# A change to a kernel

A Trainium2 kernel in Tile for eight cores. Each change is traced through the code before it is run; then its result is given, and at the end why.

## The inputs

From the reference program:

~~~python
D_MODEL = 1024
BATCH = 1
SEQ = 512
DEPTH = 1
HEAD_DIM = 64
N_HEADS = D_MODEL // HEAD_DIM
ML_HEADS = N_HEADS // 4
FOX_HEADS = (N_HEADS - ML_HEADS) // 2
MOBA_HEADS = N_HEADS - ML_HEADS - FOX_HEADS
FOX_W = FOX_HEADS * HEAD_DIM
ML_W = ML_HEADS * HEAD_DIM
MOBA_W = MOBA_HEADS * HEAD_DIM
Q_BLOCK = 128
ML_CHUNK = 64
ML_CONV = 4
MOBA_BLOCK = 256
MOBA_TOPK = 3
ALIBI_MAX = 8.0
D_FF = ((8 * D_MODEL // 3 + 255) // 256) * 256
EPS = 1e-6
SPLIT_SIZES = (FOX_W, FOX_W, FOX_W, FOX_HEADS,
               ML_W, ML_W, ML_W, ML_HEADS, ML_HEADS, ML_W,
               MOBA_W, MOBA_W, MOBA_W)
IN_COLS = sum(SPLIT_SIZES)
kernel_name = 'hybrid_fox_mlstm_moba_block'
_drawn_inputs = setup_float32
def setup_float32(seed: int = 0) -> dict:
    key = jax.random.key(0)
    ks = jax.random.split(key, 22)
    n = jax.random.normal
    f32 = jnp.float32
    return {
        'x': n(ks[0], (BATCH, SEQ, D_MODEL), f32),
        'c': n(ks[1], (BATCH, D_MODEL), f32),
        'w_ada': n(ks[2], (DEPTH, D_MODEL, 6 * D_MODEL), f32) * (0.5 * D_MODEL ** -0.5),
        'b_ada': n(ks[3], (DEPTH, 6 * D_MODEL), f32) * 0.01,
        'norm1_g': 1.0 + 0.02 * n(ks[4], (DEPTH, D_MODEL), f32),
        'norm2_g': 1.0 + 0.02 * n(ks[5], (DEPTH, D_MODEL), f32),
        'w_in': n(ks[6], (DEPTH, D_MODEL, IN_COLS), f32) * D_MODEL ** -0.5,
        'fox_f_bias': 2.0 + 0.1 * n(ks[7], (DEPTH, FOX_HEADS), f32),
        'fox_q_g': 1.0 + 0.02 * n(ks[8], (DEPTH, HEAD_DIM), f32),
        'fox_k_g': 1.0 + 0.02 * n(ks[9], (DEPTH, HEAD_DIM), f32),
        'ml_conv_w': n(ks[10], (DEPTH, ML_CONV, 2 * ML_W), f32) * ML_CONV ** -0.5,
        'ml_conv_b': 0.01 * n(ks[11], (DEPTH, 2 * ML_W), f32),
        'ml_i_bias': 0.1 * n(ks[12], (DEPTH, ML_HEADS), f32),
        'ml_f_bias': 3.0 + 0.1 * n(ks[13], (DEPTH, ML_HEADS), f32),
        'ml_h_g': 1.0 + 0.02 * n(ks[14], (DEPTH, ML_W), f32),
        'moba_q_g': 1.0 + 0.02 * n(ks[15], (DEPTH, HEAD_DIM), f32),
        'moba_k_g': 1.0 + 0.02 * n(ks[16], (DEPTH, HEAD_DIM), f32),
        'w_out': n(ks[17], (DEPTH, D_MODEL, D_MODEL), f32) * D_MODEL ** -0.5,
        'w_gate_up': n(ks[18], (DEPTH, D_MODEL, 2 * D_FF), f32) * D_MODEL ** -0.5,
        'w_down': n(ks[19], (DEPTH, D_FF, D_MODEL), f32) * D_FF ** -0.5,
    }
def setup_float32(seed=0):
    import zlib
    import numpy as np
    out = dict(_drawn_inputs(seed))
    spreads = {}
    factors = {'b_ada': 5.728,
     'norm1_g': 8.0,
     'norm2_g': 8.0,
     'fox_f_bias': 8.0,
     'fox_q_g': 8.0,
     'fox_k_g': 8.0,
     'ml_conv_b': 64.0,
     'ml_i_bias': 64.0,
     'ml_f_bias': 8.0,
     'ml_h_g': 51.671,
     'moba_q_g': 8.0,
     'moba_k_g': 8.0}
    for name, (base, spread) in spreads.items():
        noise = np.random.default_rng([zlib.crc32(name.encode()), seed]).standard_normal(out[name].shape)
        drawn = base * np.exp(spread * noise) if base else spread * noise
        out[name] = __import__('jax').numpy.asarray(drawn.astype(out[name].dtype))
    for name, factor in factors.items():
        out[name] = (out[name] * factor).astype(out[name].dtype)
    return out
def setup_inputs():
    return {k: jnp.asarray(v).astype(jnp.bfloat16) for k, v in setup_float32(0).items()}
~~~

## The kernel

This version passes the check below. Parts that the changes do not touch are left out, as marked.

~~~python
import numpy as np
import ml_dtypes
from concourse import mybir
import concourse.bass as bass
BF = mybir.dt.bfloat16
F = mybir.dt.float32
H = mybir.dt.float16
A = mybir.AluOpType
ACT = mybir.ActivationFunctionType
X = mybir.AxisListType.X
EN = mybir.EngineType
G = [list(range(8))]
CORES = ("core_a", "core_b", "hbm")
EPS = 1e-6
NEG = -1e30
def input_shard_spec():
    return {
        "w_ada": (None, CORES, None),
        "c": (None, CORES),
        "x": (None, CORES, None),
    }
def _const_tables():
# ... lines 23 to 41 left out
def kernel(tc, ins, outs):
    nc = tc.nc
    out = outs[0]
    pe, ve, ac, po, sp = nc.tensor, nc.vector, nc.scalar, nc.gpsimd, nc.sync
# ... lines 46 to 52 left out
    def gate(d, on):
        tc.add_manual_dep(d.ins, on.ins.name, sync_dep, reason="load held behind an exchange")
    def exchange(*sends):
        with tc.collective(replica_groups=G, shared_outs=[o for _, o, _ in sends], sems=len(sends)) as cc:
            incs = []
            for sem, (kind, o, i) in zip(cc.sems, sends):
                pat = {"repeat": "R p f -> S p R f"} if kind == "gather" else {"rearrange": "R p S f -> S p R f"}
                incs.append(cc.remote_dma_broadcast_einops(o, i, remote_sem=sem, **pat))
            for sem, inc, (_, o, _) in zip(cc.sems, incs, sends):
                cc.wait_inc(sem, inc, acquire=[o])
    with tc.sbuf_pool(name="sb", bufs=1) as sb, tc.psum_pool(name="ps", bufs=1) as pp, \
            tc.manual_schedule(engines={EN.PE, EN.DVE, EN.Activation, EN.Pool, EN.SP}):
        def bank(i, shape, dt, name):
            return pp.tile(shape, dt, tag=f"b{i}", name=name)
        def T(shape, dt, name):
            return sb.tile(shape, dt, name=name)
# ... lines 69 to 76 left out
        ac.dma_start(out=xo[64:128, :], in_=ins["x"][0][:, 512:1024])
# ... lines 78 to 89 left out
        wq = T([128, 8, 512], BF, "wq")
        wg = T([128, 8, 6], BF, "wg")
# ... lines 92 to 96 left out
        ct = T([128, 10], F, "ct")
# ... lines 98 to 115 left out
        ve.memset(zf[:], 0.0)
        def warm(n, bk, name):
            wb = bank(bk, [128, 512], F, name)
            for _ in range(n):
                pe.matmul(wb[:], wrm[:, 0:128], wrm[:], start=True, stop=True)
        junk = T([128, 512], BF, "junk")
        ss = T([128, 1], F, "ss")
        ac.activation(out=junk[:], in_=xo[:], func=ACT.Square, accum_out=ss[:])
        small = bank(7, [128, 512], F, "small0")
        pe.matmul(small[:, 0:1], pair_f[:], ss[:], start=True, stop=True)
        sce = T([128, 1], F, "sce")
        ac.activation(out=sce[:], in_=ccol[:], func=ACT.Exp, scale=-1.0)
        rr = T([128, 1], F, "rr")
        ac.activation(out=rr[:], in_=small[:, 0:1], func=ACT.Ln, scale=1.0 / 1024, bias=epsc[:])
        ac.activation(out=rr[:], in_=rr[:], func=ACT.Exp, scale=-0.5)
        sc1p = T([128, 1], F, "sc1p")
        ve.tensor_scalar(out=sc1p[:], in0=sce[:], scalar1=1.0, scalar2=None, op0=A.add)
        scr = T([128, 1], F, "scr")
        ve.reciprocal(out=scr[:], in_=sc1p[:])
        sct = T([128, 1], BF, "sct")
        ve.tensor_tensor(out=sct[:], in0=ccol[:], in1=scr[:], op=A.mult)
        ident_h = T([128, 128], H, "ident_h")
        ve.tensor_copy(out=ident_h[:], in_=ident)
        xn = T([128, 512], H, "xn")
        ve.tensor_scalar(out=xn[:], in0=xo[:], scalar1=rr[:], scalar2=None, op0=A.mult)
        xT = bank(1, [128, 4, 128], H, "xT")
        for j in range(4):
            pe.transpose(xT[:, j, :], xn[:, j * 128:(j + 1) * 128], ident_h[:])
        ms1 = T([128, 16], F, "ms1")
        for j in range(16):
            pe.matmul(small[:, 16 + j:17 + j], wada[:, j * 128:(j + 1) * 128], sct[:], start=True, stop=True)
        xs = T([128, 4, 128], H, "xs")
        ve.tensor_copy(out=xs[:, 0:2, :], in_=xT[:, 0:2, :])
        ve.tensor_copy(out=ms1[:], in_=small[:, 16:32])
        last_xs = ve.tensor_copy(out=xs[:, 2:4, :], in_=xT[:, 2:4, :])
        vps = bank(2, [128, 64], BF, "vps")
        pe.transpose(vps[:], rows[:], ident[0:64, 0:64])
        vecs = T([128, 64], F, "vecs")
        ve.tensor_copy(out=vecs[:], in_=vps[:])
        warm(8, 0, "wrm0")
        mg1 = T([128, 8, 16], F, "mg1")
        xg = T([128, 2, 8, 256], H, "xg")
        exchange(("gather", mg1[:], ms1[:]), *(("gather", xg[:, a], xs[:, 2 * a:2 * a + 2, :].rearrange("p j t -> p (j t)")) for a in range(2)))
        gate(sp.dma_start(out=wq[:, :, 128:256], in_=w_in[:, :, bass.ds(k_off, 128)]), last_xs)
        cf = T([128, 384], F, "cf")
        sp.dma_start(out=cf[:], in_=f_t[:, :])
        sp.dma_start(out=wq[:, :, 256:384], in_=w_in[:, :, bass.ds(v_off, 128)])
        gains = T([64, 4], BF, "gains")
        for n, nm in enumerate(("fox_q_g", "fox_k_g", "moba_q_g", "moba_k_g")):
            sp.dma_start(out=gains[:, n:n + 1], in_=ins[nm].rearrange("o k -> k o"))
        cvw = T([128, 2, 4], BF, "cvw")
        cvb = T([128, 2], BF, "cvb")
        for t in range(2):
            sp.dma_start(out=cvw[:, t, :], in_=ins["ml_conv_w"][0].rearrange("j c -> c j")[bass.ds(pm2 * 128 + t * 256, 128), :])
            sp.dma_start(out=cvb[:, t:t + 1], in_=ins["ml_conv_b"].rearrange("o k -> k o")[bass.ds(pm2 * 128 + t * 256, 128), :])
        sp.dma_start(out=wq[:, :, 384:512], in_=w_in[:, :, bass.ds(o_off, 128)])
        hg = T([128, 128], BF, "hg")
        sp.dma_start(out=hg[:], in_=ins["ml_h_g"][0:1, bass.ds(pm2 * 128, 128)].to_broadcast([128, 128]))
# ... lines 174 to 177 left out
        chunk_row = [0, 128, 256, 640, 768, 896, 384, 512]
        for ch in range(8):
            sp.dma_start(out=wo[:, ch, :], in_=w_out[chunk_row[ch]:chunk_row[ch] + 128, :])
        KA = ((0, 4, 1, 5), (2, 6, 3, 7))
        KO = KA[0] + KA[1]
# ... lines 183 to 185 left out
        def load_gu(n):
            return sp.dma_start(out=wgu[:, KO[n]], in_=wgu_d[KO[n]][:, :, bass.ds(gu_off, 352)])
        for n in range(4):
            load_gu(n)
        wd = T([128, 3, 8, 1024], BF, "wd")
        w_down = ins["w_down"][0].rearrange("(r q) n -> q r n", r=8)
        MT = ((0, 128), (128, 128), (256, 96))
        wd_list = [(j, r) for j in range(3) for r in range(8)]
        def load_wd(n):
            j, r = wd_list[n]
            q0, qn = MT[j]
            return sp.dma_start(out=wd[0:qn, j, r, :], in_=w_down[q0:q0 + qn, r, :])
        ident_f = cf[:, 0:128]
        tri_f = cf[:, 128:256]
        mask_t = cf[:, 256:384]
        qk = T([128, 4, 2, 2, 67], H, "qk")
        rawp = T([128, 2, 515], BF, "rawp")
        vaug = T([128, 4, 2, 66], BF, "vaug")
        kg = T([128, 1], F, "kg")
        mr1 = T([128, 16], F, "mr1")
        mod1 = T([128, 16], F, "mod1")
        a1 = T([128, 8], F, "a1")
        hnT = T([128, 8, 512], H, "hnT")
        NWARM = (5, 5)
        ve.memset(qk[:, :, 0, :, 64:65], 0.0)
        ve.memset(qk[:, :, 0, :, 65:67], 1.0)
        ve.memset(qk[:, :, 1, :, 64:65], 1.0)
        ve.memset(rawp[:, :, 0:3], 0.0)
        ve.memset(vaug[:, :, :, 64:65], 1.0)
        ve.memset(kg[:], 1.0)
        def front(arm):
            warm(NWARM[arm], 0, f"wrmb{arm}")
            ve.tensor_reduce(out=mr1[:], in_=mg1[:].rearrange("p r f -> p f r"), op=A.add, axis=X)
            ve.tensor_tensor(out=mod1[:], in0=mr1[:], in1=vecs[:, 0:16], op=A.add)
            ve.scalar_tensor_tensor(out=a1[:], in0=mod1[:, 8:16], scalar=1.0, in1=vecs[:, 48:56], op0=A.add, op1=A.mult)
            for a in range(2):
                for n, ch in enumerate(KA[a]):
                    o_ = hnT[:, ch, :].rearrange("p (r t) -> p r t", r=8)
                    i_ = xg[:, a, :, n * 64:(n + 1) * 64]
                    if n < 3:
                        ve.tensor_scalar(out=o_, in0=i_, scalar1=a1[:, ch:ch + 1], scalar2=mod1[:, ch:ch + 1], op0=A.mult, op1=A.add)
                    else:
                        ac.activation(out=o_, in_=i_, func=ACT.Identity, scale=a1[:, ch:ch + 1], bias=mod1[:, ch:ch + 1])
        yT = T([128, 512], BF, "yT")
        yn = T([128, 4, 128], BF, "yn")
        ms2 = T([128, 32], F, "ms2")
        def gates(small):
            for tb in range(4):
                for n, kk in enumerate(KO):
                    pe.matmul(small[:, tb * 6:tb * 6 + 6], hnT[:, kk, tb * 128:(tb + 1) * 128], wg[:, kk, :], start=(n == 0), stop=(n == 7))
            return small[:, 0:24].rearrange("p (a b) -> p a b", a=4)
        def mod2_partial(small):
            for j in range(32):
                pe.matmul(small[:, 64 + j:65 + j], wada[:, (16 + j) * 128:(17 + j) * 128], sct[:], start=True, stop=True)
        class LogSig:
            def __init__(self, T, fx, pre):
                self.mn = T([128, 4, 2], F, pre + "mn")
                ve.tensor_scalar(out=self.mn[:], in0=fx[:], scalar1=0.0, scalar2=None, op0=A.min)
                na = T([128, 4, 2], F, pre + "na")
                ve.scalar_tensor_tensor(out=na[:], in0=self.mn[:], scalar=2.0, in1=fx[:], op0=A.mult, op1=A.subtract)
                ex = T([128, 4, 2], F, pre + "ex")
                ac.activation(out=ex[:], in_=na[:], func=ACT.Exp)
                self.l1 = T([128, 4, 2], F, pre + "l1")
                ac.activation(out=self.l1[:], in_=ex[:], func=ACT.Ln, bias=1.0)
                self.lf = T([128, 4, 2], F, pre + "lf")
                self.pf = T([128, 3, 2], F, pre + "pf")
            def prefix(self):
                lf, pf = self.lf, self.pf
                ve.tensor_tensor(out=lf[:], in0=self.mn[:], in1=self.l1[:], op=A.subtract)
                ve.tensor_copy(out=pf[:, 0, :], in_=lf[:, 0, :])
                ve.tensor_tensor(out=pf[:, 1, :], in0=lf[:, 0, :], in1=lf[:, 1, :], op=A.add)
                ve.tensor_tensor(out=pf[:, 2, :], in0=pf[:, 1, :], in1=lf[:, 2, :], op=A.add)
            def cumsum(self, small):
                cum = small[:, 32:40].rearrange("p (a b) -> p a b", a=4)
                pe.matmul(cum, tri_f, self.lf[:], start=True, stop=False)
                pe.matmul(cum[:, 1:4, :], ones_f[:], self.pf[:], start=False, stop=True)
                return cum
        with tc.If(pid > 5, preferred_fallthrough_block=True), tc.sbuf_pool(name="sm", bufs=1, reuse_waits="tile") as sa:
            def TA(shape, dt, name):
                return sa.tile(shape, dt, name=name)
            front(1)
            small = bank(7, [128, 512], F, "small2")
            fg = gates(small)
            fx = TA([128, 4, 2], F, "mfx")
            ve.tensor_tensor(out=fx[:], in0=fg[:, :, 4:6], in1=gb[:, 2:4].unsqueeze(1).to_broadcast([128, 4, 2]), op=A.add)
            ls = LogSig(TA, fx, "m")
            ac.preload_act_table_set("exp_and_others")
            ix = TA([128, 4, 2], F, "mix")
            ve.tensor_tensor(out=ix[:], in0=fg[:, :, 0:2], in1=gb[:, 4:6].unsqueeze(1).to_broadcast([128, 4, 2]), op=A.add)
            ls.prefix()
            def raw_proj(t):
                raw = bank(t, [128, 512], F, f"raw{t}")
                for n, kk in enumerate(KO):
                    pe.matmul(raw[:], wq[:, kk, t * 128:(t + 1) * 128], hnT[:, kk, :], start=(n == 0), stop=(n == 7))
                if t == 0:
                    ve.tensor_copy(out=rawp[:, t, 3:515], in_=raw[:])
                else:
                    ac.copy(out=rawp[:, t, 3:515], in_=raw[:])
            raw_proj(0)
            cum = ls.cumsum(small)
            Fc = TA([128, 4, 2], F, "Fc")
            ve.tensor_copy(out=Fc[:], in_=cum)
            u = TA([128, 4, 2], F, "u")
            ve.tensor_tensor(out=u[:], in0=ix[:], in1=Fc[:], op=A.subtract)
            u16 = TA([128, 2, 2, 4], H, "u16")
            u16f = TA([128, 2, 4], F, "u16f")
            ve.tensor_scalar(out=u16f[:], in0=u[:].rearrange("p t h -> p h t"), scalar1=1.0 / 16, scalar2=None, op0=A.mult)
            ve.tensor_copy(out=u16[:, 0], in_=u16f[:])
            ve.tensor_tensor(out=u16[:, 1], in0=u16f[:], in1=u16[:, 0], op=A.subtract)
            ident16 = TA([128, 128], H, "ident16")
            ve.tensor_scalar(out=ident16[:], in0=ident, scalar1=16.0, scalar2=None, op0=A.mult)
            cvwf = TA([128, 10], F, "cvwf")
            ve.tensor_copy(out=cvwf[:, 0:8], in_=cvw[:].rearrange("p t j -> p (t j)"))
            ve.tensor_copy(out=cvwf[:, 8:10], in_=cvb[:])
            cdg = TA([128, 10, 128], BF, "cdg")
            one_b = TA([128, 1], BF, "one_b")
            ve.memset(one_b[:], 1.0)
            cln = TA([128, 2], F, "cln")
            ve.memset(cln[:, 0:1], float(np.log(EPS)))
            ve.memset(cln[:, 1:2], 1e-36)
            for j in range(10):
                ve.tensor_scalar(out=cdg[:, j, :], in0=ident, scalar1=cvwf[:, j:j + 1], scalar2=None, op0=A.mult)
            raw_proj(1)
            Mb = [TA([128, 512], F, f"Mb{h}") for h in range(2)]
            Md = [TA([128, 4, 128], F, f"Md{h}") for h in range(2)]
            Um = [TA([128, 4, 128], F, f"Um{h}") for h in range(2)]
            for h in range(2):
                po.tensor_tensor(out=Um[h][:], in0=mask_t.unsqueeze(1).to_broadcast([128, 4, 128]), in1=u[:, :, h:h + 1].to_broadcast([128, 4, 128]), op=A.subtract)
            def running_max(h):
                ub = bank(5 + h, [128, 512], F, f"ub{h}")
                for tb in range(4):
                    for part in range(2):
                        pe.matmul(ub[:, tb * 128:(tb + 1) * 128], u16[:, part, h, tb:tb + 1].to_broadcast([128, 128]), ident16[:], start=(part == 0), stop=(part == 1))
                ve.tensor_tensor_scan(out=Mb[h][:], data0=ub[:], data1=zf[:].to_broadcast([128, 512]), initial=0.0, op0=A.max, op1=A.max)
                po.tensor_tensor(out=Md[h][:], in0=Mb[h][:].rearrange("p (a b) -> p a b", a=4), in1=Um[h][:], op=A.add)
            cvs = []
            cth = []
            qkb = []
            def conv(t):
                cv = bank(2 + t, [128, 512], F, f"cv{t}")
                for j in range(4):
                    pe.matmul(cv[:], cdg[:, t * 4 + j, :], rawp[:, t, j:j + 512], start=(j == 0), stop=False)
                pe.matmul(cv[:], cdg[:, 8 + t, :], one_b[:].to_broadcast([128, 512]), start=False, stop=True)
                cvs.append(cv)
            def conv_tanh(t):
                th_ = TA([128, 512], F, f"cth{t}")
                ac.activation(out=th_[:], in_=cvs[t][:], func=ACT.Tanh, scale=0.5)
                cth.append(th_)
            def conv_silu(t):
                qb_ = TA([128, 512], BF, f"mq{t}")
                ve.scalar_tensor_tensor(out=qb_[:], in0=cth[t][:], scalar=1.0, in1=cvs[t][:], op0=A.add, op1=A.mult)
                qkb.append(qb_)
            D = [TA([128, 4, 512], H, f"D{h}") for h in range(2)]
            Dd = [TA([128, 4, 128], H, f"Dd{h}") for h in range(2)]
            PT = [TA([128, 4, 512], BF, f"mPT{h}") for h in range(2)]
# ... lines 341 to 347 left out
            def vo(tb):
                ps = bank((4, 0, 6, 4)[tb], [128, 256], F, f"vo{tb}")
                for n, kk in enumerate(KO):
                    pe.matmul(ps[:], hnT[:, kk, tb * 128:(tb + 1) * 128], wq[:, kk, 256:512], start=(n == 0), stop=(n == 7))
                return ps
            def vo_out(tb, ps):
                ac.copy(out=vaug[:, tb, :, 0:64], in_=ps[:, 0:128].rearrange("p (h d) -> p h d", h=2))
                ac.activation(out=th[:, tb, :], in_=ps[:, 128:256], func=ACT.Tanh, scale=0.5)
            def decay_off(h):
                for sbk in range(3):
                    ac.activation(out=D[h][:, sbk, (sbk + 1) * 128:512], in_=Mb[h][:, (sbk + 1) * 128:512], func=ACT.Exp, scale=-1.0, bias=u[:, sbk, h:h + 1])
            def decay_diag(h):
                ac.activation(out=Dd[h][:], in_=Md[h][:], func=ACT.Exp, scale=-1.0)
            def scores(h, sbk, bk):
                s = bank(bk, [128, 512], F, f"ms{sbk}{h}")
                pe.matmul(s[:, sbk * 128:512], qkb[1][h * 64:(h + 1) * 64, sbk * 128:(sbk + 1) * 128], qkb[0][h * 64:(h + 1) * 64, sbk * 128:512], start=True, stop=True)
                if sbk < 3:
                    ve.scalar_tensor_tensor(out=PT[h][:, sbk, (sbk + 1) * 128:512], in0=s[:, (sbk + 1) * 128:512], scalar=0.125 / 4, in1=D[h][:, sbk, (sbk + 1) * 128:512], op0=A.mult, op1=A.mult)
                ve.scalar_tensor_tensor(out=PT[h][:, sbk, sbk * 128:(sbk + 1) * 128], in0=s[:, sbk * 128:(sbk + 1) * 128], scalar=0.125 / 4, in1=Dd[h][:, sbk, :], op0=A.mult, op1=A.mult)
# ... lines 367 to 388 left out
            v3 = vo(3)
            for tb, ps in ((1, v1), (2, v2), (3, v3)):
                vo_out(tb, ps)
            ac.preload_act_table_set("natural_log_exp_and_others")
            hps = [bank((0, 1)[h], [128, 4, 66], F, f"mhps{h}") for h in range(2)]
            def weigh(h):
                for jb in range(4):
                    for sbk in range(jb + 1):
                        pe.matmul(hps[h][:, jb, 0:65], PT[h][:, sbk, jb * 128:(jb + 1) * 128], vaug[:, sbk, h, 0:65], start=(sbk == 0), stop=(sbk == jb))
                ac.activation(out=hsq[:, :, h, :], in_=hps[h][:, :, 0:65], func=ACT.Square)
            weigh(0)
            weigh(1)
            mod2_partial(small)
            ms_ = TA([128, 4, 2], F, "msum")
            Mn = TA([128, 4, 2], F, "Mn")
            for h in range(2):
                ve.tensor_reduce(out=Mn[:, :, h], in_=Um[h][:], op=A.add, axis=X)
            ve.tensor_tensor(out=ms_[:], in0=Mn[:], in1=Fc[:], op=A.add)
            em2 = TA([128, 4, 2], F, "em2")
            ac.activation(out=em2[:], in_=ms_[:], func=ACT.Exp, scale=-2.0, bias=cln[:, 0:1])
            ve.scalar_tensor_tensor(out=go[:], in0=th[:], scalar=1.0, in1=hg[:].unsqueeze(1).to_broadcast([128, 4, 128]), op0=A.add, op1=A.mult)
            for h in range(2):
                ve.tensor_reduce(out=hss[:, :, h], in_=hsq[:, :, h, 0:64], op=A.add, axis=X)
            ve.scalar_tensor_tensor(out=zz[:], in0=hsq[:, :, :, 64], scalar=EPS, in1=em2[:], op0=A.mult, op1=A.max)
            ve.scalar_tensor_tensor(out=zz[:], in0=hss[:], scalar=1.0 / 64, in1=zz[:], op0=A.mult, op1=A.add)
            ac.activation(out=rz[:], in_=zz[:], func=ACT.Ln, bias=cln[:, 1:2])
            ac.activation(out=rz[:], in_=rz[:], func=ACT.Exp, scale=-0.5)
            for h in range(2):
                ve.scalar_tensor_tensor(out=hgo[:, :, h, :], in0=hps[h][:, :, 0:64], scalar=0.5, in1=go[:, :, h * 64:(h + 1) * 64], op0=A.mult, op1=A.mult)
            for a in range(2):
                aa = slice(2 * a, 2 * a + 2)
                ve.tensor_tensor(out=yn[:, aa].rearrange("p t (h d) -> p t h d", h=2), in0=hgo[:, aa], in1=rz[:, aa].unsqueeze(3).to_broadcast([128, 2, 2, 64]), op=A.mult)
            ac.copy(out=ms2[:], in_=small[:, 64:96])
        with tc.If(pid < 6, preferred_fallthrough_block=True), tc.sbuf_pool(name="sa", bufs=1, reuse_waits="tile") as sa:
            def TA(shape, dt, name):
                return sa.tile(shape, dt, name=name)
            front(0)
            small = bank(7, [128, 512], F, "small1")
            fg = gates(small)
            fx = TA([128, 4, 2], F, "fx")
            ve.tensor_tensor(out=fx[:], in0=fg[:, :, 0:2], in1=gb[:, 0:2].unsqueeze(1).to_broadcast([128, 4, 2]), op=A.add)
            ls = LogSig(TA, fx, "s")
            gp = TA([64, 2], F, "gp")
            ve.tensor_tensor(out=gp[:, 0:1], in0=gains[:, 0:1], in1=gains[:, 1:2], op=A.mult)
            ve.tensor_tensor(out=gp[:, 1:2], in0=gains[:, 2:3], in1=gains[:, 3:4], op=A.mult)
            gd = TA([64, 1], F, "gd")
            ve.tensor_tensor(out=gd[:], in0=gp[:, 0:1], in1=gp[:, 1:2], op=A.subtract)
            gs = TA([64, 1], F, "gs")
            ve.scalar_tensor_tensor(out=gs[:], in0=gd[:], scalar=ct[0:64, 0:1], in1=gp[:, 1:2], op0=A.mult, op1=A.add)
            ve.tensor_scalar(out=kg[0:64, :], in0=gs[:], scalar1=0.125 / 16, scalar2=None, op0=A.mult)
            sq = TA([128, 4, 256], F, "sq")
            ssq = TA([128, 4, 4], F, "ssq")
            lq = TA([128, 4, 4], F, "lq")
            rq = TA([128, 4, 4], F, "rq")
            qkT = [bank(2 + h, [128, 2, 512], H, f"qkT{h}") for h in range(2)]
            qks_all = TA([128, 2, 2, 512], H, "qks")
            qks = [qks_all[:, h] for h in range(2)]
            ips = {}
            ips = {}
            def in_proj(tb):
                ps = ips[tb] = bank((0, 1, 4, 5)[tb], [128, 256], F, f"ips{tb}")
                for n, kk in enumerate(KO):
                    pe.matmul(ps[:], hnT[:, kk, tb * 128:(tb + 1) * 128], wq[:, kk, 0:256], start=(n == 0), stop=(n == 7))
            def stats(tb):
                ps = ips[tb]
                ac.activation(out=sq[:, tb, :], in_=ps[:, 0:256], func=ACT.Square)
                ve.tensor_reduce(out=ssq[:, tb, :], in_=sq[:, tb, :].rearrange("p (g d) -> p g d", g=4), op=A.add, axis=X)
                ac.activation(out=lq[:, tb, :], in_=ssq[:, tb, :], func=ACT.Ln, scale=1.0 / 64, bias=epsc[:])
                ac.activation(out=rq[:, tb, :], in_=lq[:, tb, :], func=ACT.Exp, scale=-0.5)
            vps_ = []
            def v_proj(tb):
                if not vps_:
                    vps_.append(bank(6, [128, 4, 128], F, "vproj"))
                for n, kk in enumerate(KO):
                    pe.matmul(vps_[0][:, tb, :], hnT[:, kk, tb * 128:(tb + 1) * 128], wq[:, kk, 256:384], start=(n == 0), stop=(n == 7))
            def scale_qk(tb):
                ve.tensor_tensor(out=qk[:, tb].rearrange("p t h d -> p (t h) d")[:, :, 0:64], in0=ips[tb][:, 0:256].rearrange("p (g d) -> p g d", g=4), in1=rq[:, tb, :].unsqueeze(2).to_broadcast([128, 4, 64]), op=A.mult)
            def trans(tb):
                for h in range(2):
                    for t in range(2):
                        pe.transpose(qkT[h][0:67, t, tb * 128:(tb + 1) * 128], qk[:, tb, t, h, :], ident_h[:])
            def evac(a):
                for h in range(2):
                    ac.copy(out=qks[h][0:67, 0, a * 256:(a + 1) * 256], in_=qkT[h][0:67, 0, a * 256:(a + 1) * 256])
                    ve.tensor_scalar(out=qks[h][0:67, 1, a * 256:(a + 1) * 256], in0=qkT[h][0:67, 1, a * 256:(a + 1) * 256], scalar1=kg[0:67, :], scalar2=None, op0=A.mult)
            nmq = TA([128, 4, 2], H, "nmq")
            sbank = {}
            def row_mm(qb, h, bk):
                N = (qb + 1) * 128
                s = sbank[qb, h] = bank(bk, [128, 512], F, f"s{qb}{h}")
                pe.matmul(s[:, 0:N], qks[h][0:67, 0, qb * 128:(qb + 1) * 128], qks[h][0:67, 1, 0:N], start=True, stop=False)
                pe.matmul(s[:, N - 128:N], ident, mask_nat, start=False, stop=True)
            def row_red(qb, h):
                ve.tensor_reduce(out=nmq[:, qb, h:h + 1], in_=sbank[qb, h][:, 0:(qb + 1) * 128], op=A.max, axis=X, negate=True)
            def max_t(a, hs, bk, name):
                mrow = bank(bk, [128, 2, 512], H, name)
                for h in hs:
                    for qb in (2 * a, 2 * a + 1):
                        pe.transpose(mrow[64:65, h, (qb % 2) * 128:(qb % 2 + 1) * 128], nmq[:, qb, h:h + 1], ident_h[:])
                return mrow
            def max_copy(a, hs, mrow):
                hh = slice(hs[0], hs[-1] + 1)
                ve.tensor_copy(out=qks_all[64:65, hh, 0, a * 256:(a + 1) * 256], in_=mrow[64:65, hh, 0:256])
            def probs(h, kbs, a, bk, name):
                tot = sum(min(256, (2 * a + 2 - kb) * 128) for kb in kbs)
                s = bank(bk, [128, 512], F, "t" + name)
                o = 0
                pos = {}
# ... lines 497 to 503 left out
                    for i in range(n // 128):
                        pos[(q0 + i, kb)] = o + i * 128
                    o += n
                P = TA([128, o], BF, name)
                ac.activation(out=P[:], in_=s[:, 0:o], func=ACT.Exp, scale=16.0)
                return {key: P[:, c:c + 128] for key, c in pos.items()}
            hps = {}
            rl = TA([128, 2, 4], F, "rl")
            def weigh(h, a, blocks):
                for qb in (2 * a, 2 * a + 1):
                    for kb in range(qb + 1):
                        pe.matmul(hps[h][:, qb, 0:65], blocks[(qb, kb)], vaug[:, kb, h, 0:65], start=(kb == 0), stop=(kb == qb))
                qs = slice(2 * a, 2 * a + 2)
                ve.reciprocal(out=rl[:, h, qs], in_=hps[h][:, qs, 64])
                ve.tensor_tensor(out=yn[:, qs, h * 64:(h + 1) * 64], in0=hps[h][:, qs, 0:64], in1=rl[:, h, qs].unsqueeze(2).to_broadcast([128, 2, 64]), op=A.mult)
            in_proj(0)
            ls.prefix()
            stats(0)
            in_proj(1)
            cum = ls.cumsum(small)
            scale_qk(0)
            stats(1)
            ncum = TA([128, 4, 2], F, "ncum")
            ve.scalar_tensor_tensor(out=ncum[:], in0=cum, scalar=ct[:, 1:2], in1=ct[:, 2:10].rearrange("p (a b) -> p a b", a=4), op0=A.mult, op1=A.add)
            r1 = TA([128, 4, 2], F, "r1")
            ve.tensor_copy(out=qk[:, :, 1, :, 65], in_=ncum[:])
            ve.tensor_tensor(out=r1[:], in0=ncum[:], in1=qk[:, :, 1, :, 65], op=A.subtract)
            ve.tensor_copy(out=qk[:, :, 1, :, 66], in_=r1[:])
            scale_qk(1)
            in_proj(2)
            stats(2)
            trans(0)
            trans(1)
            in_proj(3)
            scale_qk(2)
            evac(0)
            trans(2)
            row_mm(0, 0, 0)
            row_mm(0, 1, 1)
            row_mm(1, 0, 4)
            for tb in range(3):
                v_proj(tb)
            row_mm(1, 1, 0)
            stats(3)
            row_red(0, 0)
            row_red(0, 1)
            scale_qk(3)
            row_red(1, 0)
            row_red(1, 1)
            trans(3)
            evac(1)
            mA = max_t(0, (0, 1), 2, "mrowA")
            row_mm(2, 0, 0)
            row_mm(3, 0, 1)
            row_mm(2, 1, 4)
            row_mm(3, 1, 5)
            v_proj(3)
            max_copy(0, (0, 1), mA)
            row_red(2, 0)
            row_red(3, 0)
            bA0 = probs(0, (0, 1), 0, 3, "PA0")
            mB = max_t(1, (0,), 2, "mrowB")
            row_red(2, 1)
            max_copy(1, (0,), mB)
            row_red(3, 1)
            bA1 = probs(1, (0, 1), 0, 3, "PA1")
            ac.copy(out=vaug[:, :, :, 0:64], in_=vps_[0][:].rearrange("p t (h d) -> p t h d", h=2))
            bB0 = probs(0, (0, 1), 1, 0, "PB0")
            bB0.update(probs(0, (2, 3), 1, 1, "PC0"))
            mod2_partial(small)
            mC = max_t(1, (1,), 2, "mrowC")
            max_copy(1, (1,), mC)
            bB1 = probs(1, (0, 1), 1, 4, "PB1")
            bB1.update(probs(1, (2, 3), 1, 5, "PC1"))
            ac.copy(out=ms2[:], in_=small[:, 64:96])
            hps = {h: bank((6, 3)[h], [128, 4, 66], F, f"hps{h}") for h in range(2)}
            weigh(0, 0, bA0)
            weigh(1, 0, bA1)
            weigh(0, 1, bB0)
            weigh(1, 1, bB1)
        yps = [bank((4, 7)[a], [128, 256], BF, f"yps{a}") for a in range(2)]
        for a in range(2):
            for i in range(2):
                pe.transpose(yps[a][:, i * 128:(i + 1) * 128], yn[:, 2 * a + i, :], ident)
        ac.copy(out=yT[:, 0:256], in_=yps[0][:])
        arm_done = ve.tensor_copy(out=yT[:, 256:512], in_=yps[1][:])
        yall = T([128, 8, 64], BF, "yall")
# ... lines 591 to 595 left out
        NW = 7
        for n in range(NW):
            load_wd(n)
        warm(4, 5, "wrm2")
        ops = [bank(c, [128, 256], F, f"ops{c}") for c in range(2)]
        def out_proj(c):
            for ch in range(8):
                for hf in range(2):
                    pe.matmul(ops[c][hf * 64:(hf + 1) * 64, :], yall[:, ch, :], wo[:, ch, hf * 512 + c * 256:hf * 512 + c * 256 + 256], start=(ch == 0), stop=(ch == 7))
        mr2 = T([128, 32], F, "mr2")
        ve.tensor_reduce(out=mr2[:], in_=mg2[:].rearrange("p r f -> p f r"), op=A.add, axis=X)
        mod2 = T([128, 32], F, "mod2")
        ve.tensor_tensor(out=mod2[:], in0=mr2[:], in1=vecs[:, 16:48], op=A.add)
        m2h = T([128, 32], H, "m2h")
        ve.tensor_copy(out=m2h[:], in_=mod2[:])
        ve.scalar_tensor_tensor(out=m2h[:, 16:24], in0=mod2[:, 16:24], scalar=1.0, in1=vecs[:, 56:64], op0=A.add, op1=A.mult)
        def row_bcast(n, bk):
            gps = bank(bk, [128, 512], F, f"gps{n}")
            for ch in range(8):
                hf = ch // 4
                pe.matmul(gps[hf * 64:(hf + 1) * 64, (ch % 4) * 128:(ch % 4 + 1) * 128], m2h[:, n * 8 + ch:n * 8 + ch + 1].to_broadcast([128, 64]), ident_h[:], start=True, stop=True)
            return gps
        def in_sbuf(gps, n):
            gt = T([128, 512], F, f"gt{n}")
            ac.copy(out=gt[:], in_=gps[:])
            return gt
        out_proj(0)
# ... lines 623 to 630 left out
        for c in range(2):
            cs = slice(c * 256, (c + 1) * 256)
            ve.tensor_tensor(out=x2[:, cs], in0=ops[c][:], in1=g1[:, cs], op=A.mult)
            ve.tensor_tensor(out=x2[:, cs], in0=x2[:, cs], in1=xo[:, cs], op=A.add)
            ac.activation(out=junk[:, cs], in_=x2[:, cs], func=ACT.Square, accum_out=s2[:, c:c + 1])
        s2p = bank(6, [128, 1], F, "s2p")
        for c in range(2):
            pe.matmul(s2p[:], pair_f[:], s2[:, c:c + 1], start=(c == 0), stop=(c == 1))
        ve.tensor_tensor(out=x2a[:], in0=x2[:], in1=a2p[:], op=A.mult)
        r2_ = T([128, 1], F, "r2_")
        ac.activation(out=r2_[:], in_=s2p[:], func=ACT.Ln, scale=1.0 / 1024, bias=epsc[:])
        ac.activation(out=r2_[:], in_=r2_[:], func=ACT.Exp, scale=-0.5)
        hmn = T([128, 512], BF, "hmn")
        tps = [bank(7 - c, [128, 2, 128], BF, f"tps{c}") for c in range(2)]
        hm = T([128, 2, 256], BF, "hm")
        hall = T([128, 2, 8, 256], BF, "hall")
        for c in range(2):
            cs = slice(c * 256, (c + 1) * 256)
            ve.scalar_tensor_tensor(out=hmn[:, cs], in0=x2a[:, cs], scalar=r2_[:], in1=b2p[:, cs], op0=A.mult, op1=A.add)
            for j in (2 * c, 2 * c + 1):
                pe.transpose(tps[c][:, j - 2 * c, :], hmn[:, j * 128:(j + 1) * 128], ident)
        for c in range(2):
            src = tps[c][:].rearrange("p a b -> p (a b)")
            if c == 0:
                ac.copy(out=hm[:, c, :], in_=src)
            else:
                last_hm = ve.tensor_copy(out=hm[:, c, :], in_=src)
        ac.preload_act_table_set("silu_and_others")
# ... lines 659 to 661 left out
        for n in range(NW + 1, 24):
            load_wd(n)
        warm(6, 6, "wrm3")
        hT = T([128, 3, 512], BF, "hT")
        hd = T([128, 3, 8, 64], BF, "hd")
        pgu = [[bank(2 * m + t, [128, 512], F, f"pgu{m}{t}") for t in range(2)] for m in range(3)]
        for a in range(2):
            for m, (q0, qn) in enumerate(MT):
# ... lines 670 to 678 left out
        def down(m, c):
            qn = MT[m][1]
            for r in range(8):
                for hf in range(2):
                    pe.matmul(dps[c][hf * 64:(hf + 1) * 64, :], hd[0:qn, m, r, :], wd[0:qn, m, r, hf * 512 + c * 256:hf * 512 + c * 256 + 256], start=(m == 0 and r == 0), stop=(m == 2 and r == 7))
# ... lines 684 to 700 left out
~~~

## The check

Each version is built for the chip and then run in the instruction-level simulator with its race detector on. The run must end, and the outputs must be finite and agree with the reference within bounds. A version can fail by a data race, a semaphore race, a deadlock, NaN or inf, wrong values, a read of memory that it has not written, or a refusal by the build. The simulator fills memory that was never written with NaN and refuses most reads of bytes that still belong to an earlier tile. Tile gives a tile its slot at its first write; tiles of one tag take their slots in the order in which the code first writes them, while other ready work may be reordered; a deadlock over slots is found when the kernel is built. The race detector takes semaphore waits and drains, with what follows from them, as order. Queue order serves between TensorE's matmuls and transposes, except in the row-tile case below; on another engine it does not order a compute instruction's write after an earlier compute instruction's read, whatever the distance. It also counts as data races, when nothing orders them, two engines on one PSUM bank and 32-partition quadrant, reads included; two matmuls from different row tiles of one tiling mode into one bank and quadrant; and two Pool instructions in which different Q7 cores both read or both write the same 16 partitions, the cores being counted from each operand's start partition. A wait on an engine's compute instruction covers its earlier compute instructions. Most reads of SBUF or PSUM bytes last written under another tensor's name are refused, padding included.

## Change 1, to the kernel above

~~~diff
--- before.py
+++ after.py
@@ -206,33 +206,31 @@
         mod1 = T([128, 16], F, "mod1")
         a1 = T([128, 8], F, "a1")
         hnT = T([128, 8, 512], H, "hnT")
-        NWARM = (5, 5)
         ve.memset(qk[:, :, 0, :, 64:65], 0.0)
         ve.memset(qk[:, :, 0, :, 65:67], 1.0)
         ve.memset(qk[:, :, 1, :, 64:65], 1.0)
         ve.memset(rawp[:, :, 0:3], 0.0)
         ve.memset(vaug[:, :, :, 64:65], 1.0)
         ve.memset(kg[:], 1.0)
-        def front(arm):
-            warm(NWARM[arm], 0, f"wrmb{arm}")
-            ve.tensor_reduce(out=mr1[:], in_=mg1[:].rearrange("p r f -> p f r"), op=A.add, axis=X)
-            ve.tensor_tensor(out=mod1[:], in0=mr1[:], in1=vecs[:, 0:16], op=A.add)
-            ve.scalar_tensor_tensor(out=a1[:], in0=mod1[:, 8:16], scalar=1.0, in1=vecs[:, 48:56], op0=A.add, op1=A.mult)
-            for a in range(2):
-                for n, ch in enumerate(KA[a]):
-                    o_ = hnT[:, ch, :].rearrange("p (r t) -> p r t", r=8)
-                    i_ = xg[:, a, :, n * 64:(n + 1) * 64]
-                    if n < 3:
-                        ve.tensor_scalar(out=o_, in0=i_, scalar1=a1[:, ch:ch + 1], scalar2=mod1[:, ch:ch + 1], op0=A.mult, op1=A.add)
-                    else:
-                        ac.activation(out=o_, in_=i_, func=ACT.Identity, scale=a1[:, ch:ch + 1], bias=mod1[:, ch:ch + 1])
+        ve.tensor_reduce(out=mr1[:], in_=mg1[:].rearrange("p r f -> p f r"), op=A.add, axis=X)
+        ve.tensor_tensor(out=mod1[:], in0=mr1[:], in1=vecs[:, 0:16], op=A.add)
+        ve.scalar_tensor_tensor(out=a1[:], in0=mod1[:, 8:16], scalar=1.0, in1=vecs[:, 48:56], op0=A.add, op1=A.mult)
+        for a in range(2):
+            for n, ch in enumerate(KA[a]):
+                o_ = hnT[:, ch, :].rearrange("p (r t) -> p r t", r=8)
+                i_ = xg[:, a, :, n * 64:(n + 1) * 64]
+                if n < 3:
+                    ve.tensor_scalar(out=o_, in0=i_, scalar1=a1[:, ch:ch + 1], scalar2=mod1[:, ch:ch + 1], op0=A.mult, op1=A.add)
+                else:
+                    ac.activation(out=o_, in_=i_, func=ACT.Identity, scale=a1[:, ch:ch + 1], bias=mod1[:, ch:ch + 1])
         yT = T([128, 512], BF, "yT")
         yn = T([128, 4, 128], BF, "yn")
         ms2 = T([128, 32], F, "ms2")
-        def gates(small):
-            for tb in range(4):
-                for n, kk in enumerate(KO):
-                    pe.matmul(small[:, tb * 6:tb * 6 + 6], hnT[:, kk, tb * 128:(tb + 1) * 128], wg[:, kk, :], start=(n == 0), stop=(n == 7))
+        def gates(small, also):
+            for n, kk in enumerate(KO):
+                also(n, kk)
+                for tb in range(4):
+                    pe.matmul(small[:, tb * 6:tb * 6 + 6], hnT[:, kk, tb * 128:(tb + 1) * 128], wg[:, kk, :], start=(n == 0 and tb == 0), stop=(n == 7 and tb == 3))
             return small[:, 0:24].rearrange("p (a b) -> p a b", a=4)
         def mod2_partial(small):
             for j in range(32):
@@ -263,9 +261,9 @@
         with tc.If(pid > 5, preferred_fallthrough_block=True), tc.sbuf_pool(name="sm", bufs=1, reuse_waits="tile") as sa:
             def TA(shape, dt, name):
                 return sa.tile(shape, dt, name=name)
-            front(1)
             small = bank(7, [128, 512], F, "small2")
-            fg = gates(small)
+            raw0 = bank(0, [128, 512], F, "raw0")
+            fg = gates(small, lambda n, kk: pe.matmul(raw0[:], wq[:, kk, 0:128], hnT[:, kk, :], start=(n == 0), stop=(n == 7)))
             fx = TA([128, 4, 2], F, "mfx")
             ve.tensor_tensor(out=fx[:], in0=fg[:, :, 4:6], in1=gb[:, 2:4].unsqueeze(1).to_broadcast([128, 4, 2]), op=A.add)
             ls = LogSig(TA, fx, "m")
@@ -273,16 +271,12 @@
             ix = TA([128, 4, 2], F, "mix")
             ve.tensor_tensor(out=ix[:], in0=fg[:, :, 0:2], in1=gb[:, 4:6].unsqueeze(1).to_broadcast([128, 4, 2]), op=A.add)
             ls.prefix()
-            def raw_proj(t):
-                raw = bank(t, [128, 512], F, f"raw{t}")
-                for n, kk in enumerate(KO):
-                    pe.matmul(raw[:], wq[:, kk, t * 128:(t + 1) * 128], hnT[:, kk, :], start=(n == 0), stop=(n == 7))
-                if t == 0:
-                    ve.tensor_copy(out=rawp[:, t, 3:515], in_=raw[:])
-                else:
-                    ac.copy(out=rawp[:, t, 3:515], in_=raw[:])
-            raw_proj(0)
+            ve.tensor_copy(out=rawp[:, 0, 3:515], in_=raw0[:])
+            raw1 = bank(1, [128, 512], F, "raw1")
+            for n, kk in enumerate(KO):
+                pe.matmul(raw1[:], wq[:, kk, 128:256], hnT[:, kk, :], start=(n == 0), stop=(n == 7))
             cum = ls.cumsum(small)
+            ac.copy(out=rawp[:, 1, 3:515], in_=raw1[:])
             Fc = TA([128, 4, 2], F, "Fc")
             ve.tensor_copy(out=Fc[:], in_=cum)
             u = TA([128, 4, 2], F, "u")
@@ -305,7 +299,6 @@
             ve.memset(cln[:, 1:2], 1e-36)
             for j in range(10):
                 ve.tensor_scalar(out=cdg[:, j, :], in0=ident, scalar1=cvwf[:, j:j + 1], scalar2=None, op0=A.mult)
-            raw_proj(1)
             Mb = [TA([128, 512], F, f"Mb{h}") for h in range(2)]
             Md = [TA([128, 4, 128], F, f"Md{h}") for h in range(2)]
             Um = [TA([128, 4, 128], F, f"Um{h}") for h in range(2)]
@@ -422,20 +415,18 @@
         with tc.If(pid < 6, preferred_fallthrough_block=True), tc.sbuf_pool(name="sa", bufs=1, reuse_waits="tile") as sa:
             def TA(shape, dt, name):
                 return sa.tile(shape, dt, name=name)
-            front(0)
             small = bank(7, [128, 512], F, "small1")
-            fg = gates(small)
+            ips = [bank((0, 1, 4, 5)[tb], [128, 256], F, f"ips{tb}") for tb in range(4)]
+            def q_proj(n, kk):
+                for tb in range(4):
+                    pe.matmul(ips[tb][:, 0:128], hnT[:, kk, tb * 128:(tb + 1) * 128], wq[:, kk, 0:128], start=(n == 0), stop=(n == 7))
+            def k_proj(tb):
+                for n, kk in enumerate(KO):
+                    pe.matmul(ips[tb][:, 128:256], hnT[:, kk, tb * 128:(tb + 1) * 128], wq[:, kk, 128:256], start=(n == 0), stop=(n == 7))
+            fg = gates(small, q_proj)
             fx = TA([128, 4, 2], F, "fx")
             ve.tensor_tensor(out=fx[:], in0=fg[:, :, 0:2], in1=gb[:, 0:2].unsqueeze(1).to_broadcast([128, 4, 2]), op=A.add)
             ls = LogSig(TA, fx, "s")
-            gp = TA([64, 2], F, "gp")
-            ve.tensor_tensor(out=gp[:, 0:1], in0=gains[:, 0:1], in1=gains[:, 1:2], op=A.mult)
-            ve.tensor_tensor(out=gp[:, 1:2], in0=gains[:, 2:3], in1=gains[:, 3:4], op=A.mult)
-            gd = TA([64, 1], F, "gd")
-            ve.tensor_tensor(out=gd[:], in0=gp[:, 0:1], in1=gp[:, 1:2], op=A.subtract)
-            gs = TA([64, 1], F, "gs")
-            ve.scalar_tensor_tensor(out=gs[:], in0=gd[:], scalar=ct[0:64, 0:1], in1=gp[:, 1:2], op0=A.mult, op1=A.add)
-            ve.tensor_scalar(out=kg[0:64, :], in0=gs[:], scalar1=0.125 / 16, scalar2=None, op0=A.mult)
             sq = TA([128, 4, 256], F, "sq")
             ssq = TA([128, 4, 4], F, "ssq")
             lq = TA([128, 4, 4], F, "lq")
@@ -443,12 +434,6 @@
             qkT = [bank(2 + h, [128, 2, 512], H, f"qkT{h}") for h in range(2)]
             qks_all = TA([128, 2, 2, 512], H, "qks")
             qks = [qks_all[:, h] for h in range(2)]
-            ips = {}
-            ips = {}
-            def in_proj(tb):
-                ps = ips[tb] = bank((0, 1, 4, 5)[tb], [128, 256], F, f"ips{tb}")
-                for n, kk in enumerate(KO):
-                    pe.matmul(ps[:], hnT[:, kk, tb * 128:(tb + 1) * 128], wq[:, kk, 0:256], start=(n == 0), stop=(n == 7))
             def stats(tb):
                 ps = ips[tb]
                 ac.activation(out=sq[:, tb, :], in_=ps[:, 0:256], func=ACT.Square)
@@ -516,13 +501,23 @@
                 qs = slice(2 * a, 2 * a + 2)
                 ve.reciprocal(out=rl[:, h, qs], in_=hps[h][:, qs, 64])
                 ve.tensor_tensor(out=yn[:, qs, h * 64:(h + 1) * 64], in0=hps[h][:, qs, 0:64], in1=rl[:, h, qs].unsqueeze(2).to_broadcast([128, 2, 64]), op=A.mult)
-            in_proj(0)
+            for tb in range(4):
+                k_proj(tb)
+            cum = ls.cumsum(small)
+            v_proj(0)
+            v_proj(1)
             ls.prefix()
             stats(0)
-            in_proj(1)
-            cum = ls.cumsum(small)
             scale_qk(0)
             stats(1)
+            gp = TA([64, 2], F, "gp")
+            ve.tensor_tensor(out=gp[:, 0:1], in0=gains[:, 0:1], in1=gains[:, 1:2], op=A.mult)
+            ve.tensor_tensor(out=gp[:, 1:2], in0=gains[:, 2:3], in1=gains[:, 3:4], op=A.mult)
+            gd = TA([64, 1], F, "gd")
+            ve.tensor_tensor(out=gd[:], in0=gp[:, 0:1], in1=gp[:, 1:2], op=A.subtract)
+            gs = TA([64, 1], F, "gs")
+            ve.scalar_tensor_tensor(out=gs[:], in0=gd[:], scalar=ct[0:64, 0:1], in1=gp[:, 1:2], op0=A.mult, op1=A.add)
+            ve.tensor_scalar(out=kg[0:64, :], in0=gs[:], scalar1=0.125 / 16, scalar2=None, op0=A.mult)
             ncum = TA([128, 4, 2], F, "ncum")
             ve.scalar_tensor_tensor(out=ncum[:], in0=cum, scalar=ct[:, 1:2], in1=ct[:, 2:10].rearrange("p (a b) -> p a b", a=4), op0=A.mult, op1=A.add)
             r1 = TA([128, 4, 2], F, "r1")
@@ -530,34 +525,31 @@
             ve.tensor_tensor(out=r1[:], in0=ncum[:], in1=qk[:, :, 1, :, 65], op=A.subtract)
             ve.tensor_copy(out=qk[:, :, 1, :, 66], in_=r1[:])
             scale_qk(1)
-            in_proj(2)
-            stats(2)
             trans(0)
             trans(1)
-            in_proj(3)
+            stats(2)
+            evac(0)
             scale_qk(2)
-            evac(0)
+            stats(3)
             trans(2)
+            v_proj(2)
             row_mm(0, 0, 0)
             row_mm(0, 1, 1)
             row_mm(1, 0, 4)
-            for tb in range(3):
-                v_proj(tb)
-            row_mm(1, 1, 0)
-            stats(3)
+            scale_qk(3)
+            trans(3)
             row_red(0, 0)
             row_red(0, 1)
-            scale_qk(3)
             row_red(1, 0)
+            evac(1)
+            v_proj(3)
+            row_mm(1, 1, 0)
             row_red(1, 1)
-            trans(3)
-            evac(1)
             mA = max_t(0, (0, 1), 2, "mrowA")
             row_mm(2, 0, 0)
             row_mm(3, 0, 1)
             row_mm(2, 1, 4)
             row_mm(3, 1, 5)
-            v_proj(3)
             max_copy(0, (0, 1), mA)
             row_red(2, 0)
             row_red(3, 0)
~~~

### Trace

1. The diff, hunk by hunk.
 - `front(arm)` and `NWARM` go; the `mr1`, `mod1`, `a1`, `hnT` work is written once, ahead of both `tc.If` blocks, without `warm` on bank 0.
 - `gates(small, also)`: loop order becomes kk outer, tb inner; bank 7, columns 0:24; start only at n=0, tb=0; `also` is called inside.
 - mLSTM arm: `raw0` (bank 0) is filled through `also`; `raw1` (bank 1) moves ahead of `cumsum`, its evacuation after it; `raw_proj` goes.
 - Other arm: `ips` become four tiles in banks 0, 1, 4, 5; `q_proj` fills columns 0:128 and `k_proj` 128:256; `in_proj` goes; the `gp`/`gd`/`gs`/`kg` lines move later.
 - Other arm's driver: four `k_proj`, `ls.cumsum(small)`, two `v_proj`, `ls.prefix()`, then `stats(0)`; later calls are reordered over banks 0 to 6.

2. Hoisted front. `mr1` reads `mg1`, which `exchange` receives with `acquire=[o]`. `vecs`, `xg` and `KA` are defined earlier. `mod1` is written before `a1`, and `a1` before `hnT`. For a=0, n=0, ch=0: input `xg[:, 0, :, 0:64]` is [128,8,64], output 8x64 = 512 columns. For a=1, n=3, ch=7: `xg[:, 1, :, 192:256]`. `KA` covers 0..7, so all of `hnT` is written. Both arms read it afterwards. The removed `wrmb` tiles had no reader. Closed.

3. Do the interleaved gate groups in bank 7 lose sums? With n=0, tb=0, `start=True` clears the bits of bank 7 over all four quadrants and writes columns 0:6. With n=0, tb=1, `start=False` goes to columns 6:12, whose bits are clear, so it overwrites; tb=2 and tb=3 do the same for 12:18 and 18:24. At n=1..7 every column has its bit set and adds. The Trainium skill's PSUM page names this idiom: `first_mm` only on the first matmul of the bank, later groups on disjoint columns. The `also` matmuls go to banks 0, 1, 4, 5 and clear nothing in bank 7. The last is n=7, tb=3 with stop. Values hold.

4. Does `k_proj` spoil the q half of `ips`? `q_proj` at n=0 starts each of the four banks in columns 0:128, and by n=7 all four groups are complete. Then `k_proj(tb)` at n=0 clears the whole bank's bits but not its data, and writes 128:256; n=1..7 accumulate there. The q columns get no further matmul. `stats` reads 0:256 after both. Closed; `ps[:, 0:256]` is fully written.

5. mLSTM arm. `raw0` is complete when `gates` returns; `ve.tensor_copy(out=rawp[:, 0, 3:515], in_=raw0[:])` follows. The `raw1` loop runs n=0..7 in bank 1, then `cumsum`, then `ac.copy`. In this arm `ls.prefix()` stands before `cum = ls.cumsum(small)`, so `lf` and `pf` have been written by VectorE when the matmul names them. `rawp` columns 0:3 come from the memset. `conv` reads follow. `vo` later reuses banks 4, 0, 6, 4, after `raw0` has been copied. Closed.

6. Other arm, opening. `LogSig.__init__` writes `mn`, `na`, `ex`, `l1`. For the two others it only does `self.lf = T([128, 4, 2], F, pre + "lf")` and `self.pf = T([128, 3, 2], F, pre + "pf")`: tiles are declared and nothing is written. The only writers of `slf` and `spf` are in `prefix()`: `ve.tensor_tensor(out=lf[:], ...)`, `ve.tensor_copy(out=pf[:, 0, :], ...)` and two adds.

7. Is the first read of those two after their write? Code order now is
 `for tb in range(4): k_proj(tb)`, `cum = ls.cumsum(small)`, `v_proj(0)`, `v_proj(1)`, `ls.prefix()`.
 `cumsum` emits `pe.matmul(cum, tri_f, self.lf[:], start=True, stop=False)` and `pe.matmul(cum[:, 1:4, :], ones_f[:], self.pf[:], start=False, stop=True)` at the call. Both read tiles with no earlier writer. Nothing is deferred: `cumsum` is a plain method, not a closure held for later.

8. Could scheduling or dependency tracking turn this round? Dependencies come from access history in code order. At the matmul, `slf` has no writer, so no read-after-write edge exists; the later `prefix` write is a write after a read and, if anything, waits for the matmul. Other engines' progress cannot supply a wait that has no recorded producer. The before version had `ls.prefix()` after `in_proj(0)` and `cumsum` after `in_proj(1)`, so the order was turned over by this hunk. The mLSTM arm's `prefix` writes tiles `mlf`/`mpf` of another pool, and that arm runs only for pid > 5; those bytes would be another tensor's anyway.

9. Consequence. Cores 0 to 5 take this arm. The matmul names 8 fp32 columns of `slf` and 6 of `spf`, never written under those names. In addition, a tile gets its slot at its first write, so at the read the tile has none yet. Whether the builder or the simulator speaks first, the fault is a read of unwritten data. If it ran on, NaN or leftovers would reach `ncum`, then `qk` columns 65:67.

10. Remaining order in this arm. The `kg` writes stand before `evac(0)`, its first reader; `kg[64:67]` comes from the memset. The `ncum` columns are written before `trans(0)`.
 - PE then runs `trans(2)`, `v_proj(2)`, `row_mm(0,0,0)`, `(0,1,1)`, `(1,0,4)`, `trans(3)`, `v_proj(3)`, `row_mm(1,1,0)`.
 - VectorE runs its share of `evac(0)`, `scale_qk(2)`, the reduce of `stats(3)`, `scale_qk(3)`, `row_red(0,0)`, `(0,1)`, `(1,0)`, its share of `evac(1)`, `row_red(1,1)`.
 - `trans(3)` needs `scale_qk(3)`, which stands ahead of every `row_red`. `row_mm(1,1,0)` reuses bank 0 and needs `row_red(0,0)`, which stands before `evac(1)`. No cycle appears. Bank 4 needs `scale_qk(2)` and bank 5 `scale_qk(3)`, both ahead.

11. `v_proj`: bank 6, tb=0..3 in disjoint columns. Each group is finished before the next `start=True`, so cleared bits cost nothing. `vproj` is read by `ac.copy` after `v_proj(3)`. Closed. The body of `probs` is partly left out, but the diff does not change it.

12. Weighing. The PSUM interleaving, the bank reuse and the queue order all close. One fault is certain on every schedule: the non-mLSTM arm's `cumsum` reads `slf` and `spf` before `prefix` has written them. The forecast is a failure by a read of memory never written; a slot deadlock reported by the build, or NaN in the outputs, are less likely names for the same fault.

Verdict before the run: it reads memory that it has not written, or goes out of bounds (chance of passing: 3 in 100).

### Result

The version read memory that it had not written, or went out of bounds.

~~~text
concourse.bass_interp.WorkerFailure: Worker process crashed during simulation: 1 (exit code 1), 2 (exit code 1), 3 (exit code 1), 4 (exit code 1), 5 (exit code 1), 6 (exit code 1)
Worker 1 raised RuntimeError: Attempt to read data for sbuf tensor slf_808 (id: 101) accessed memory that's uninitialized
(The other workers' errors are in this exception's `raised`, and on stderr.)
~~~

## Trying a fix

Step 7 found it: the message's `slf_808` (id 101) is the `lf` tile of `LogSig` with prefix "s", and six crashed workers match the six cores of `pid < 6`. The repair must put `ls.prefix()` before `cumsum`; the mLSTM arm already has that order.

~~~diff
--- before.py
+++ after.py
@@ -504,8 +504,8 @@
             for tb in range(4):
                 k_proj(tb)
+            ls.prefix()
             cum = ls.cumsum(small)
             v_proj(0)
             v_proj(1)
-            ls.prefix()
             stats(0)
             scale_qk(0)
~~~

With `prefix` first, both `cumsum` matmuls get recorded producers for all of `lf` and `pf`. VectorE's own order stays the same, and `prefix` needs only `gates`, `mn` and `l1`, so TensorE's wait closes no cycle. No tile or space is added. What remains is a second fault hidden by the early crash, in the reordered banks or the interleaved bank 7 sums; the printed lines show none, so passing is likely. Chance of passing: 88 in 100.

The patched version passed the check.

The pass confirms that in the `pid < 6` arm both `cumsum` matmuls now follow the writes of `lf` and `pf`; the patched version was not run on a chip. The patch cures the fault: the missing data dependency is supplied and no other order is added. It keeps every part of the change and gives up only a read that was never valid. Moving `ls.prefix()` ahead of the `k_proj` loop would serve too. The reordered hunks ran together, so none is proven alone.

## Why change 1 failed

The deciding rule is the checker's, on memory never written. The missing edge follows from how dependencies are recorded, which is from access history in code order. Before the change these lines were protected by their place alone: `ls.prefix()` followed `in_proj(0)`, and `cumsum` followed `in_proj(1)`.

On a chip (not run) the matmul would sum whatever those SBUF bytes held, since the `prefix` write comes after it in code order and no wait holds the matmul back for that write. The decay terms in `ncum` would be wrong, so the fault is real there too.

The trace in hindsight. Steps 6, 7 and 8 decided it, and they hold. Step 9's "Cores 0 to 5 take this arm" rests on the definition of `pid`, which is not printed. The message lists six workers, 1 to 6, which fits the count but does not show the mapping. Step 9 left open whether builder or simulator would object first; the simulator did. The bank interleaving of steps 3 and 4 and the queue order of step 10 stand in the patched version as well, apart from the moved `prefix`, so its pass supports them in the simulator.

To carry over. When a change reorders calls to helpers or methods in a driver sequence, list for each call the tiles it reads and confirm that the call writing them still comes earlier in code order, separately in each arm. A tile declared in a constructor is not yet written.
